# A change to a kernel

A Trainium2 kernel in Tile. Each change is traced through the code before it is run; then its result is given, and at the end why.

## The inputs

From the reference program:

~~~python
D_MODEL = 1024
BATCH = 1
SEQ = 1024
DEPTH = 1
HGRN_EXPAND = 128
HGRN_WIDTH = D_MODEL
HGRN_HEADS = HGRN_WIDTH // HGRN_EXPAND
HGRN_HEAD_V = HGRN_WIDTH // HGRN_HEADS
HGRN_CHUNK = 16
POOL_WINDOWS = (2, 4, 8, 16)
POOL_GROUPS = len(POOL_WINDOWS)
POOL_WIDTH = D_MODEL
POOL_GROUP_DIM = POOL_WIDTH // POOL_GROUPS
D_FF = 4 * D_MODEL
IN_COLS = 4 * HGRN_WIDTH + POOL_WIDTH + 2 * D_MODEL
DEEPNORM_ALPHA = (2.0 * DEPTH) ** 0.25
DEEPNORM_BETA = (8.0 * DEPTH) ** -0.25
LN_EPS = 1e-5
RMS_EPS = 1e-6
kernel_name = "hgrn2_multiscale_pool_gated_hybrid_deepnorm"
_drawn_inputs = setup_inputs
def setup_inputs(seed: int = 0) -> dict:
    key = jax.random.key(seed)
    ks = jax.random.split(key, 15)
    f32 = jnp.float32
    nrm = lambda k, s: jax.random.normal(k, s, f32)
    return {
        "x": nrm(ks[0], (BATCH, SEQ, D_MODEL)),
        "w_in": nrm(ks[1], (DEPTH, D_MODEL, IN_COLS)) * D_MODEL ** -0.5,
        "lb_logits": nrm(ks[2], (DEPTH + 1, HGRN_WIDTH)) * 0.5,
        "hgrn_norm_g": 1.0 + 0.05 * nrm(ks[3], (DEPTH, HGRN_WIDTH)),
        "w_a": nrm(ks[4], (DEPTH, HGRN_WIDTH, D_MODEL)) * HGRN_WIDTH ** -0.5,
        "w_pool": nrm(ks[5], (DEPTH, POOL_GROUPS, POOL_GROUP_DIM, POOL_GROUP_DIM)) * POOL_GROUP_DIM ** -0.5,
        "pool_scale": 1.0 + 0.05 * nrm(ks[6], (DEPTH, POOL_WIDTH)),
        "w_out": nrm(ks[7], (DEPTH, D_MODEL, D_MODEL)) * (D_MODEL ** -0.5) * DEEPNORM_BETA,
        "ln1_g": 1.0 + 0.05 * nrm(ks[8], (DEPTH, D_MODEL)),
        "ln1_b": 0.02 * nrm(ks[9], (DEPTH, D_MODEL)),
        "w_up": nrm(ks[10], (DEPTH, D_MODEL, D_FF)) * D_MODEL ** -0.5,
        "w_down": nrm(ks[11], (DEPTH, D_FF, D_MODEL)) * (D_FF ** -0.5) * DEEPNORM_BETA,
        "ln2_g": 1.0 + 0.05 * nrm(ks[12], (DEPTH, D_MODEL)),
        "ln2_b": 0.02 * nrm(ks[13], (DEPTH, D_MODEL)),
    }
def setup_inputs(seed=0):
    import zlib
    import numpy as np
    out = dict(_drawn_inputs(seed))
    spreads = {}
    factors = {'lb_logits': 6.24, 'hgrn_norm_g': 8.0, 'pool_scale': 4.593, 'ln1_b': 2.727, 'ln2_b': 2.755}
    for name, (base, spread) in spreads.items():
        noise = np.random.default_rng([zlib.crc32(name.encode()), seed]).standard_normal(out[name].shape)
        drawn = base * np.exp(spread * noise) if base else spread * noise
        out[name] = __import__('jax').numpy.asarray(drawn.astype(out[name].dtype))
    for name, factor in factors.items():
        out[name] = (out[name] * factor).astype(out[name].dtype)
    return out
~~~

## The kernel

This version passes the check below. Parts that the changes do not touch are left out, as marked.

~~~python
import math
from contextlib import ExitStack, contextmanager, nullcontext
import concourse.bass as bass
import concourse.tile as tile
from concourse import mybir
from concourse.masks import make_identity
from concourse._compat import with_exitstack
F32 = mybir.dt.float32
F32R = mybir.dt.float32r
U32 = mybir.dt.uint32
AF = mybir.ActivationFunctionType
ALU = mybir.AluOpType
_TC = dict(schedule_with_timeline_sim=True)
P = 128
S = 1024
D = 1024
FF = 4096
KT = D // P
HEADS = 8
HALF = 512
CH = HALF // P
SUB = 16
NB = HALF // SUB
HALO = 16
LINE = 16
NW = 10
PRIO_LAST = 3000
QUARTER = HALF // 2
PRIO = 60
IDLE_PRODUCTS = 12
WINDOWS = (2, 4, 8, 16)
ALPHA = 2.0 ** 0.25
LN_EPS = 1e-5
RMS_EPS = 1e-6
QSCALE = float(P) ** -0.5
PSUM = bass.MemoryType.PSUM
@with_exitstack
def tile_hybrid_block(
    ctx: ExitStack,
    tc: tile.TileContext,
    x: bass.AP,
    w_in: bass.AP,
    lb_logits: bass.AP,
    hgrn_norm_g: bass.AP,
    w_a: bass.AP,
    w_pool: bass.AP,
    pool_scale: bass.AP,
    w_out: bass.AP,
    ln1_g: bass.AP,
    ln1_b: bass.AP,
    w_up: bass.AP,
    w_down: bass.AP,
    ln2_g: bass.AP,
    ln2_b: bass.AP,
    out: bass.AP,
):
    nc = tc.nc
    V, A, G, PE = nc.vector, nc.scalar, nc.gpsimd, nc.tensor
    x2, out2 = x[0], out[0]
    w_in, w_a, w_out, w_up, w_down, w_pool = (
        t[0] for t in (w_in, w_a, w_out, w_up, w_down, w_pool)
    )
    const = ctx.enter_context(tc.tile_pool(name="const", bufs=1))
    pp = ctx.enter_context(tc.tile_pool(name="pp", bufs=4, space=PSUM))
    hd = ctx.enter_context(tc.tile_pool(name="hd", bufs=1, space=bass.MemoryType.DRAM))
    stat = ctx.enter_context(tc.tile_pool(name="stat", bufs=1))
    pad = ctx.enter_context(tc.tile_pool(name="pad", bufs=1, side="right"))
    G.memset(pad.tile([P, 24], F32, name="pad_top"), 0.0)
    rows_scope, w_scope = ExitStack(), ExitStack()
    act = ctx.enter_context(tc.tile_pool(name="act", bufs=28))
    seq = [0]
    def nm(s):
        seq[0] += 1
        return f"{s}_{seq[0]}"
    def act_tile():
        return act.tile([P, 2, HALF], F32R, tag="act", name=nm("act"))
    def ps_tile(tag="pj", bufs=4):
        return pp.tile([P, HALF], F32, tag=tag, name=nm("ps_" + tag), bufs=bufs)
    def f(t):
        return t.bitcast(F32)
    def mm3(ps, terms):
        n = len(terms)
        for i, (wh, wl, xh, xl) in enumerate(terms):
            PE.matmul(ps, wh, xh, start=i == 0, stop=False)
            PE.matmul(ps, wh, xl, start=False, stop=False)
            PE.matmul(ps, wl, xh, start=False, stop=i == n - 1)
    def split_act(src):
        t = act_tile()
        hi, lo = t[:, 0], t[:, 1]
        A.copy(hi, src)
        V.tensor_sub(lo, src, f(hi))
        return hi, lo
    def split(src, tile_of):
        hi, lo = tile_of(), tile_of()
        A.copy(hi, src)
        V.tensor_sub(lo, src, f(hi))
        return hi, lo
    def split_into(t, src):
        hi = A.copy(t[:, 0], src)
        return V.tensor_sub(t[:, 1], src, f(t[:, 0])), hi
    ident = const.tile([P, P], F32, name="ident")
    make_identity(nc, ident)
    cmask = const.tile([P, P], F32, name="cmask")
    G.memset(cmask, 1.0)
    G.affine_select(
        out=cmask, in_=cmask, compare_op=ALU.is_ge, fill=0.0, base=0,
        pattern=[[1, P]], channel_multiplier=-1,
    )
    eps_rms = const.tile([P, 1], F32, name="eps_rms")
    G.memset(eps_rms, RMS_EPS)
    eps_ln = const.tile([P, 1], F32, name="eps_ln")
    G.memset(eps_ln, LN_EPS)
    inv_n = const.tile([P, HALO], F32, name="inv_n")
    for i in range(HALO):
        G.memset(inv_n[:, i : i + 1], 1.0 / (i + 1))
    r = [None] * 8
    xp = {name: [None] * CH for name in ("a11", "a12", "a22", "s1", "s2", "s3", "s4")}
    made_last, made_hi = {}, {}
    @contextmanager
    def behind_parts(name):
        with tc.issue_after(made_last[name]), tc.issue_after(made_hi[name]):
            yield
    def transposed(tiles, off, kp, tag):
        ps = ps_tile(tag, 2)
        for c in range(CH):
            done = PE.transpose(ps[:, c * P : (c + 1) * P], tiles[c][:, off + kp * P : off + (kp + 1) * P], ident)
        return ps, done.ins
    def in_parts(name, kp, src):
        xp[name][kp] = act_tile()
        made_last[name], made_hi[name] = (i.ins for i in split_into(xp[name][kp], src))
    xt = [[None] * CH for _ in range(3)]
    def first_tokens(name, *tags):
        for kp in range(CH):
            ps, _ = transposed(r[:CH], HALF if name == "a12" else 0, kp, tags[kp % len(tags)])
            in_parts(name, kp, ps)
            A.copy(xt[name == "a12"][kp], ps)
    def second_tokens(name, *tags):
        a11, a12, s = xt
        turned = []
        for kp in range(CH):
            if name in ("s3", "a22"):
                ps, done = transposed(r[CH:], HALF if name == "a22" else 0, kp, tags[kp % len(tags)])
                turned.append(done)
            if name == "s3":
                V.tensor_sub(s[kp], a11[kp], ps)
# ... lines 146 to 153 left out
    def prod(ps, w, name, first):
        wh, wl = w
        for k in range(CH):
            th, tl = xp[name][k][:, 0], xp[name][k][:, 1]
            PE.matmul(ps, wh[:, k], th, start=first and k == 0, stop=False, skip_group_check=True)
            PE.matmul(ps, wh[:, k], tl, start=False, stop=False, skip_group_check=True)
            PE.matmul(ps, wl[:, k], th, start=False, stop=k == CH - 1, skip_group_check=True)
    def raw_tile():
        return wq.tile([P, CH, 2, P], F32, tag="raw", name=nm("raw"), bufs=2)
    def w_blocks(src, c1, c2, tile_of=raw_tile):
        raw = tile_of(), tile_of()
        def load(*which):
            for kh in range(2):
                rows_of = src[kh * HALF : (kh + 1) * HALF, :].rearrange("(k p) c -> p k c", p=P)
                if c2 == c1 + P and len(which) == 2:
                    done = nc.sync.dma_start(
                        out=raw[kh].rearrange("p k n c -> p k (n c)"), in_=rows_of[:, :, c1 : c1 + 2 * P]
                    )
                else:
                    for n in which:
                        c = (c1, c2)[n]
                        done = nc.sync.dma_start(out=raw[kh][:, :, n], in_=rows_of[:, :, c : c + P])
            return done
        return raw, load
    def loaded_blocks(*args):
        raw, load = w_blocks(*args)
        load(0, 1)
        return raw
    def w_tile():
        return wq.tile([P, CH, P], F32R, tag="w", name=nm("w"), bufs=NW)
    def w_part(src):
        return split(src, w_tile)
    def w_diff(a, b):
        t = wq.tile([P, CH, P], F32, tag="t", name=nm("t"), bufs=2)
        V.tensor_sub(t, a, b)
        return t
    n_c = [0]
    def c_wide(short=None):
        n_c[0] += short is None
        pool, n = (wq, 2) if (n_c[0] % 3 == 0 if short is None else short) else (ca, 4)
        return pool.tile([P, HALF + 2 * HALO], F32, tag="c", name=nm("c"), bufs=n)[:, : HALO + HALF]
    spare = []
    def c_tile(short=None):
        return spare.pop() if spare else c_wide(short)[:, HALO:]
    def c_soon():
        return c_tile(True)
    def c_late():
        return c_tile(False)
    def pair(raw, rooms, takes, pz_tag="pj", twin=False, pc_tag="pj"):
        b11, b12, b21, b22 = raw if len(raw) == 4 else (raw[kh][:, :, n] for kh in range(2) for n in range(2))
        c, ps = {}, {}
        def copied(room, ps):
            t = room()
            A.copy(t, ps)
            return t
        def added(t, ps):
            V.tensor_add(t, t, ps)
            return t
        def t3():
            c["t"] = w_diff(b22, b12)
            return w_part(c["t"])
        def t2():
            if not twin:
                V.tensor_add(c["t"], c["t"], b11)
            return w_part(c["t"])
        def t4():
            if not twin:
                V.tensor_sub(c["t"], b21, c["t"])
                return w_part(c["t"])
            V.tensor_add(c["t"], c["t"], b11)
            V.tensor_sub(b21, b21, c["t"])
            return w_part(b21)
        def t1():
            return w_part(w_diff(b12, b11))
        def p1(w):
            ps["a"] = ps_tile()
            prod(ps["a"], w, "a11", True)
            c[11] = copied(rooms[0], ps["a"])
        def p2(w):
            ps["c"] = ps_tile(pc_tag, 4 if pc_tag == "pj" else 2)
            prod(ps["c"], w, "a12", True)
        def p7(w):
            ps["z"] = ps_tile(pz_tag, 4 if pz_tag == "pj" else 2)
            prod(ps["z"], w, "s3", True)
            with tc.high_priority(PRIO):
                takes[0](added(c[11], ps["c"]))
                c[22] = copied(rooms[2], ps["z"])
        def p6(w):
            prod(ps["a"], w, "s2", False)
            with tc.high_priority(PRIO):
                c[21] = copied(rooms[1], ps["a"])
                if twin:
                    takes[2](added(c[21], ps["z"]))
        def p4(w):
            prod(ps["z"], w, "a22", False)
            if not twin:
                with tc.high_priority(PRIO):
                    takes[2](added(c[21], ps["z"]))
        def p5(w):
            prod(ps["a"], w, "s1", False)
            with tc.high_priority(PRIO):
                takes[3](added(c[22], ps["a"]))
        def p3(w):
            prod(ps["a"], w, "s4", False)
            with tc.high_priority(PRIO):
                takes[1](ps["a"])
        def t0():
            return w_part(b11)
        def b_21():
            return w_part(b21)
        def b_22():
            return w_part(b22)
# ... lines 266 to 275 left out
    def run(*pairs, made=(), behind=()):
        for i, steps in enumerate(zip(*pairs)):
            made_now = list(made[i]) if made else []
            if made_now:
                made_now.pop(0)()
            with tc.issue_after(made_last[behind[i]]) if behind and behind[i] else nullcontext():
                ws = [{operand: operand() for operand in operands} for operands, _ in steps]
            for n in range(len(ws[0])):
                if made_now:
                    made_now.pop(0)()
                for w, (_, products) in zip(ws, steps):
                    operand, product = products[n]
                    product(w[operand])
    def run_second(pairs, third):
        def later(name, tag=None, after=None):
            def made():
                with tc.issue_after(made_last[after]) if after else nullcontext():
                    second_tokens(name, tag)
            return made
# ... lines 295 to 304 left out
    def row_tile():
        return w_tile().rearrange("p k c -> p (k c)")
    def dram(name, width=HALF):
        return hd.tile([P, width], F32, tag=name, name=name)
    vd = [[dram(f"v{u}_{nh}", CH * HALF) for nh in range(2)] for u in range(2)]
    ca = ctx.enter_context(tc.tile_pool(name="ca", bufs=4, reuse_waits="tile"))
    wq = w_scope.enter_context(tc.tile_pool(name="wq", bufs=1, side="right", reuse_waits="tile"))
    with tc.tile_pool(name="xr", bufs=8, side="right", reuse_waits="tile") as xr:
        prm_r = xr.tile([32, P], F32, tag="prm", name="prm_r", bufs=1)
# ... lines 314 to 316 left out
        prm = const.tile([P, 32], F32, name="prm")
        ps = ps_tile("hg", 2)
        for _ in range(IDLE_PRODUCTS):
            PE.matmul(ps[:, P : 2 * P], ident, ident, start=True, stop=True)
        PE.transpose(ps[:, 0:32], prm_r, ident[0:32, 0:32])
        V.tensor_copy(prm, ps[:, 0:32])
        g_col, pscale = prm[:, 16:24], prm[:, 24:32]
        lb = const.tile([P, 8], F32, name="lb")
        one_lb = const.tile([P, 8], F32, name="one_lb")
        e01 = const.tile([P, 16], F32, name="e01")
# ... lines 327 to 334 left out
        x_rows = [xr.tile([P, CH, D], F32, name=f"x{u}", bufs=1) for u in range(2)]
        for t in range(8):
            r[t] = x_rows[t // CH][:, t % CH]
        xt[:] = (
            [xr.tile([P, HALF], F32, name=f"xt{i}", bufs=1) for i in range(CH)],
            [r[c][:, :HALF] for c in range(CH)], [r[c][:, HALF:] for c in range(CH)],
        )
        def load_x(u, w):
            rows_of = x2[u * HALF : (u + 1) * HALF, w].rearrange("(t p) c -> p t c", p=P)
            nc.sync.dma_start(out=x_rows[u][:, :, w], in_=rows_of)
        def act_rows():
            return [f(act_tile()) for _ in range(2)]
        def wide_rows():
            return [xr.tile([P, CH, HALF], F32, tag="b", name=nm("b"), bufs=1)]
        def raw_tile_rows():
            return [raw_tile().rearrange("p k n c -> p (k n c)").rearrange("p (k c) -> p k c", c=HALF) for _ in range(2)]
        def load_block(tiles, kh, nh, ks=None):
            n = CH // len(tiles)
            for i, t in enumerate(tiles):
                k0, k1 = ks or (i * n, i * n + n)
                rows_of = w_in[kh * HALF + k0 * P : kh * HALF + k1 * P, 2 * D + nh * HALF : 2 * D + (nh + 1) * HALF]
                nc.sync.dma_start(out=t[:, k0:k1] if ks else t, in_=rows_of.rearrange("(k p) c -> p k c", p=P))
        def rows_of_block(tiles):
            return [t[:, k] for t in tiles for k in range(CH // len(tiles))]
        blocks = b11, b22, b21, b12 = wide_rows(), raw_tile_rows(), act_rows(), act_rows()
        for k0, k1 in ((0, 1), (1, 2), (2, 4)):
            load_x(0, slice(k0 * P, k1 * P))
            load_block(b11, 0, 0, (k0, k1))
        load_x(0, slice(HALF, D))
        load_block(b21, 1, 0)
        load_x(1, slice(0, HALF))
        load_block(b22, 1, 1)
        load_block(b12, 0, 1)
        load_x(1, slice(HALF, D))
        b11, b22, b21, b12 = (rows_of_block(t) for t in blocks)
        def parts(rows):
            return [split(row, row_tile) for row in rows]
        def three(ps, w, name, k, c, first):
            t = slice(c * P, (c + 1) * P)
            th, tl = xp[name][k][:, 0, t], xp[name][k][:, 1, t]
            PE.matmul(ps, th, w[k][0], start=first, stop=False, skip_group_check=True)
            PE.matmul(ps, th, w[k][1], start=False, stop=False, skip_group_check=True)
            PE.matmul(ps, tl, w[k][0], start=False, stop=k == CH - 1, skip_group_check=True)
        chain = [ps_tile() for _ in range(CH)]
        def onto_chain(w, name, first, take):
            for k in range(CH):
                for c in range(CH):
                    three(chain[c], w, name, k, c, first and k == 0)
            with tc.high_priority(PRIO):
                for c in range(CH):
                    take(c, chain[c])
        def by_rows(w, name, take):
            for c in range(CH):
                ps = ps_tile("hg", 2)
                for k in range(CH):
                    three(ps, w, name, k, c, k == 0)
                with tc.high_priority(PRIO):
                    take(c, ps)
        def put(u, nh, c, t):
            nc.sync.dma_start(out=vd[u][nh].rearrange("p (c d) -> p c d", d=HALF)[:, c], in_=t)
        c11, c21, c22 = ([None] * CH for _ in range(3))
        taken = {}
        def copied(rooms, room):
            def take(c, ps):
                rooms[c] = room()
                A.copy(rooms[c], ps)
            return take
        def take_p2(c, ps):
            V.tensor_add(c11[c], c11[c], ps)
            put(0, 0, c, c11[c])
        def take_p4(c, ps):
            c21[c] = r[CH + c][:, HALF:]
            taken["a22", c] = V.tensor_add(c21[c], c22[c], ps).ins
        def take_p6(c, ps):
            made_last["p6"] = taken["s2", c] = V.tensor_add(c21[c], c21[c], ps).ins
            put(1, 0, c, c21[c])
        def take_p5(c, ps):
            V.tensor_add(c22[c], c22[c], ps)
            put(1, 1, c, c22[c])
        def take_p3(c, ps):
            t = c_soon()
            A.copy(t, ps)
            put(0, 1, c, t)
        first_tokens("a11", "tr", "tr", "hg", "hg")
        w = parts(b11)
        first_tokens("a12", "tr")
        onto_chain(w, "a11", True, copied(c11, c_late))
        with behind_parts("a11"):
            w = parts(b21)
# ... lines 424 to 457 left out
        onto_chain(w, "s4", False, take_p3)
    od = [[dram(f"o{h}_{u}") for u in range(2)] for h in range(HEADS)]
    ogd = [[dram(f"og{h}_{u}") for u in range(2)] for h in range(HEADS)]
    gad = [[dram(f"ga{j}_{u}") for u in range(2)] for j in range(8)]
    gbd = [[dram(f"gb{j}_{u}") for u in range(2)] for j in range(8)]
    pod = [[dram(f"po{j}_{u}") for u in range(2)] for j in range(8)]
    pbd = [[dram(f"pb{j}_{u}") for u in range(2)] for j in range(8)]
    osd = {name: [dram(f"{name}_{kp}") for kp in range(CH)] for name in ("s1", "s2", "s3", "s4")}
    merged = [[None] * KT for _ in range(2)]
    def raw_rows(src, k2, cc):
        raw = raw_tile().rearrange("p k n c -> p (k n c)").rearrange("p (k c) -> p k c", c=HALF)
        rows_of = src[k2 * P : (k2 + 2) * P, cc * HALF : (cc + 1) * HALF].rearrange("(k p) c -> p k c", p=P)
        nc.sync.dma_start(out=raw, in_=rows_of)
        return raw
    def loaded(src, tile_of):
        t = tile_of()
        nc.sync.dma_start(out=t, in_=src)
        return t
    def o_operand(name):
        where = dict(a11=lambda kp: od[kp][0], a12=lambda kp: od[kp + CH][0], a22=lambda kp: od[kp + CH][1])
        for kp in range(CH):
            src = where[name](kp) if name in where else osd[name][kp]
            xp[name][kp] = act_tile()
            split_into(xp[name][kp], loaded(src, c_tile))
    def o_sums(kp, tile_of=c_tile):
        a11, a21, a12, a22 = (loaded(od[k][u], tile_of) for k, u in ((kp, 0), (kp, 1), (kp + CH, 0), (kp + CH, 1)))
        V.tensor_add(a22, a21, a22)
        V.tensor_sub(a21, a11, a21)
        V.tensor_sub(a11, a22, a11)
        V.tensor_sub(a12, a12, a11)
        for name, t in zip(("s3", "s2", "s1", "s4"), (a21, a11, a22, a12)):
            nc.sync.dma_start(out=osd[name][kp], in_=t)
    hg_scope = ExitStack()
    hgp = hg_scope.enter_context(tc.tile_pool(name="hgp", bufs=1, reuse_waits="tile"))
    mg_scope = ExitStack()
    with tc.tile_pool(name="tmp", bufs=1, side="right", reuse_waits="tile") as tmp:
        starts = hgp.tile([P, NB // 2, SUB], F32, name="starts")
        G.memset(starts, 0.0)
        G.memset(starts[:, :, 0:1], 1.0)
        att = [hgp.tile([P, CH, P], F32, name=f"att{i}") for i in range(1)]
        for t in att:
            G.memset(t, 0.0)
        RINGS = dict(q=3, f=3, og=2, v=2, tA=2, tC=2, st=2)
        def tt(tag, dtype=F32):
            pool = tmp if tag in ("q", "f", "og", "v") else hgp
            return pool.tile([P, HALF], dtype, tag=tag, name=nm(tag), bufs=RINGS.get(tag, 1))
        def small(tag, shape, bufs=2):
            n = math.prod(shape[1:])
            t = hgp.tile([P, max(n, LINE)], F32, tag=tag, name=nm(tag), bufs=bufs)[:, :n]
            return t if len(shape) == 2 else t.rearrange("p (a b) -> p a b", b=shape[2])
        def head_inputs(h, behind=()):
            fs, qs = [None, None], [None, None]
            def room_f():
                fs[1] = tt("f")
                return fs[1]
            def take_f(u):
                def take(src):
                    t = fs[u] = fs[u] or tt("f")
                    A.activation(t, src, AF.Sigmoid)
                    A.activation(t, t, AF.Identity, bias=lb[:, h : h + 1], scale=one_lb[:, h : h + 1])
                return take
            def take_q(u):
                def take(src):
                    t = qs[u] = tt("q")
                    A.activation(t, src, AF.Sigmoid)
                    V.scalar_tensor_tensor(t, src, QSCALE, t, ALU.mult, ALU.mult)
                return take
            run(pair(
                loaded_blocks(w_in, h * P, D + h * P), (c_soon, c_late, room_f),
                (take_q(0), take_f(0), take_q(1), take_f(1)),
            ), behind=behind)
            return fs, qs
        def values(h, u):
            src = vd[u][h // CH].rearrange("p (c d) -> p c d", d=HALF)[:, :, h % CH * P : (h % CH + 1) * P]
            return loaded(src, lambda: tmp.tile([P, CH, P], F32, tag="v", name=nm("v"), bufs=RINGS["v"]))
        def output_gates(h):
            def take(dst, src=False):
                def put(t):
                    s = c_late() if src else t
                    A.activation(s, t, AF.Sigmoid)
                    nc.sync.dma_start(out=dst, in_=s)
                return put
            run(pair(
                loaded_blocks(w_in, 3 * D + h * P, 3 * D + (h + 1) * P), (c_soon, c_late, c_late),
                (take(ogd[h][0]), take(ogd[h + 1][0], True), take(ogd[h][1]), take(ogd[h + 1][1])),
            ))
        def gates(j):
            spare = j == KT - 1
            rooms = [lambda tag=tag: tt(tag) for tag in ("q", "f", "og")] if spare else (c_soon, c_late, c_late)
            def take(dst, src=None, more=None):
                def put(t):
                    s = (tt("v") if spare else c_late()) if src else t
                    more_of = loaded(more, lambda: tt("v")) if more is not None else None
                    A.activation(s, t, AF.Sigmoid)
                    if more_of is not None:
                        V.tensor_mul(s, s, more_of)
                    nc.sync.dma_start(out=dst if more is None else more, in_=s)
                return put
            more = pbd[j] if spare else (None, None)
            run(pair(
                loaded_blocks(w_in, 5 * D + j * P, 6 * D + j * P), rooms,
                (take(gad[j][0]), take(gbd[j][0], True, more[0]), take(gad[j][1]), take(gbd[j][1], False, more[1])),
            ))
        def pool_products(g):
            tags = iter(("q", "f", "og", "v") * 3)
            def room(dtype=F32):
                return tt(next(tags), dtype)
# ... lines 565 to 567 left out
            for u in range(2):
                pl = [split(loaded(pod[2 * g + i][u], room), row_tile) for i in range(2)]
                for i in range(2):
                    w = slice(i * P, (i + 1) * P)
                    j = 2 * g + i
                    t = room() if j == KT - 1 else loaded(gbd[j][u], room)
                    ps = ps_tile()
                    mm3(ps, [(wh[:, c, w], wl[:, c, w], *pl[c]) for c in range(2)])
                    if j == KT - 1:
# ... lines 577 to 580 left out
        def pooled(g):
            j, win = 2 * g, WINDOWS[g]
            def mean(c, u):
                for lo in (QUARTER, 0):
                    pv = c[:, lo : lo + HALO + QUARTER]
                    cur = pv
                    for lev in range(g + 1):
# ... lines 588 to 591 left out
                    n = HALO
                    if u == 0 and lo == 0:
                        n += win - 1
                        V.tensor_mul(cur[:, HALO:n], cur[:, HALO:n], inv_n[:, : win - 1])
                        V.tensor_sub(pv[:, HALO:n], cur[:, HALO:n], pv[:, HALO:n])
                    V.scalar_tensor_tensor(pv[:, n:], cur[:, n:], 1.0 / win, pv[:, n:], ALU.mult, ALU.subtract)
            def put(c, i, u):
                nc.sync.dma_start(out=pod[j + i][u], in_=c[:, HALO:])
            wide = [[None, None], [None, None]]
            before = small("bef", [P, HALO])
            def room(i, u):
                wide[i][u] = c_wide(False)
                return wide[i][u][:, HALO:]
            def first(c, i):
                G.memset(c[:, :HALO], 0.0)
                mean(c, 0)
                put(c, i, 0)
            def second(c, i):
                mean(c, 1)
                put(c, i, 1)
            def take_11(_):
                c = wide[0][0]
                A.copy(before, c[:, HALF:])
                first(c, 0)
            def take_21(_):
                c = wide[0][1]
                A.copy(c[:, :HALO], before)
                second(c, 0)
            def take_12(ps):
                c, c22 = c_wide(True), wide[1][1]
                A.copy(c[:, HALO:], ps)
                A.copy(c22[:, :HALO], c[:, HALF:])
                first(c, 1)
                second(c22, 1)
# ... lines 626 to 629 left out
        def blk(t):
            return t.rearrange("p (b s) -> p b s", s=SUB)
        def pairs_of(t):
            return t.rearrange("p (b e s) -> p b e s", e=2, s=SUB)
        def half64(t, e):
            return t.rearrange("p (c e b s) -> p c e b s", e=2, b=2, s=2 * SUB)[:, :, e]
        def bc(a, shape):
            return a.unsqueeze(len(a.shape)).to_broadcast(shape)
        def hgrn(h, u, ft, q, v, og, state):
            fd = tt("tA")
            for i in range(2):
                w = slice(i * QUARTER, (i + 1) * QUARTER)
                V.tensor_tensor_scan(fd[:, w], starts.rearrange("p b s -> p (b s)"), ft[:, w], 1.0, ALU.max, ALU.mult)
            k = ft
            A.activation(k, ft, AF.Identity, bias=cmask[:, P - 1 : P], scale=-1.0)
            r = tt("tC")
            for i in range(CH):
                w = slice(i * P, (i + 1) * P)
                V.reciprocal(r[:, w], fd[:, w])
            T = small("T", [P, NB])
            G.tensor_copy(T, blk(fd)[:, :, SUB - 1])
            T2 = T.rearrange("p (b e) -> p b e", e=2)
            p32 = small("p32", [P, CH, 4])
            p32f = p32.rearrange("p c b -> p (c b)")
            G.tensor_mul(p32f, T2[:, :, 0], T2[:, :, 1])
            p64 = small("p64", [P, CH, 2])
            p32p = p32f.rearrange("p (b e) -> p b e", e=2)
            G.tensor_mul(p64.rearrange("p c e -> p (c e)"), p32p[:, :, 0], p32p[:, :, 1])
            dec = small("dec", [P, CH])
            G.tensor_mul(dec, p64[:, :, 0], p64[:, :, 1])
            eq = small("eq", [P, CH, 4])
            G.memset(eq[:, :, 0:1], 1.0)
            G.tensor_copy(eq[:, :, 1], p32[:, :, 0])
            G.tensor_copy(eq[:, :, 2], p64[:, :, 0])
            G.tensor_mul(eq[:, :, 3], p64[:, :, 0], p32[:, :, 2])
            ek = small("ek", [P, CH, 4])
            G.memset(ek[:, :, 3:4], 1.0)
            G.tensor_copy(ek[:, :, 2], p32[:, :, 3])
            G.tensor_copy(ek[:, :, 1], p64[:, :, 1])
            G.tensor_mul(ek[:, :, 0], p64[:, :, 1], p32[:, :, 1])
            V.tensor_mul(q, q, fd)
            kc = tt("tD")
            V.tensor_mul(kc, k, r)
            kr = tt("tE")
            V.tensor_mul(blk(kr), blk(kc), bc(T, [P, NB, SUB]))
            A.copy(pairs_of(kc)[:, :, 0], pairs_of(kr)[:, :, 0])
            qc = tt("tF")
            A.copy(pairs_of(qc)[:, :, 1], pairs_of(q)[:, :, 1])
            V.tensor_mul(
                pairs_of(qc)[:, :, 0], pairs_of(q)[:, :, 0],
                bc(pairs_of(r)[:, :, 0, SUB - 1], [P, NB // 2, SUB]),
            )
            V.tensor_mul(pairs_of(q)[:, :, 1], pairs_of(q)[:, :, 1], bc(T2[:, :, 0], [P, NB // 2, SUB]))
            V.tensor_mul(pairs_of(kr)[:, :, 0], pairs_of(kr)[:, :, 0], bc(T2[:, :, 1], [P, NB // 2, SUB]))
            q64 = hgp.tile([P, CH, 2, 32], F32, tag="q64", name=nm("q64"))
            k64 = hgp.tile([P, CH, 2, 32], F32, tag="k64", name=nm("k64"))
            A.copy(q64[:, :, 0], half64(q, 1)[:, :, 0])
            V.tensor_mul(q64[:, :, 1], half64(q, 1)[:, :, 1], bc(p32[:, :, 2], [P, CH, 32]))
            A.copy(k64[:, :, 1], half64(kr, 0)[:, :, 1])
            V.tensor_mul(k64[:, :, 0], half64(kr, 0)[:, :, 0], bc(p32[:, :, 1], [P, CH, 32]))
            qi = tt("tA")
            b32 = lambda t: t.rearrange("p (b s) -> p b s", s=32)
            V.tensor_mul(b32(qi), b32(q), bc(eq.rearrange("p c b -> p (c b)"), [P, 16, 32]))
            ke = tt("tC")
            V.tensor_mul(b32(ke), b32(kr), bc(ek.rearrange("p c b -> p (c b)"), [P, 16, 32]))
            pt = ps_tile("tr", 2)
            for c in range(CH):
                PE.transpose(pt[:, c * P : (c + 1) * P], ke[:, c * P : (c + 1) * P], ident)
            ket = tt("tH")
            A.copy(ket, pt)
            ds = ps_tile("hg", 2)
            for c in range(CH):
                PE.matmul(ds[:, c * P : (c + 1) * P], ket[:, c * P : (c + 1) * P], v[:, c], start=True, stop=True)
            st = tt("st")
            for c in range(CH):
                o = st[:, c * P : (c + 1) * P]
                if state is None and c == 0:
                    V.tensor_copy(o, ds[:, 0:P])
                else:
                    prev = state[:, 3 * P :] if c == 0 else st[:, (c - 1) * P : c * P]
                    V.scalar_tensor_tensor(o, prev, dec[:, c : c + 1], ds[:, c * P : (c + 1) * P], ALU.mult, ALU.add)
            sc = ps_tile("hg", 2)
            for c in range(CH):
                w = slice(c * P, (c + 1) * P)
                PE.matmul(sc[:, w], kc[:, w], qc[:, w], start=True, stop=True)
            for c in range(CH):
                PE.matmul(
                    sc[0:64, c * P + 64 : (c + 1) * P],
                    k64[:, c].rearrange("p a b -> p (a b)"),
                    q64[:, c].rearrange("p a b -> p (a b)"),
                    start=True, stop=True,
                )
            for c in range(CH):
                for b in (0, 2):
                    lo = c * P + b * 32
                    PE.matmul(
                        sc[b * 32 : b * 32 + 32, lo + 32 : lo + 64],
                        kr[:, lo : lo + 32], q[:, lo + 32 : lo + 64], start=True, stop=True,
                    )
            at = att[(2 * h + u) % 1]
            V.copy_predicated(
                at, cmask.bitcast(U32).unsqueeze(1).to_broadcast([P, CH, P]),
                sc.rearrange("p (c t) -> p c t", t=P),
            )
            o = ps_tile("hg", 2)
            for c in range(CH):
                w = slice(c * P, (c + 1) * P)
                first = state is None and c == 0
                PE.matmul(o[:, w], at[:, c], v[:, c], start=True, stop=first)
                if not first:
                    prev = state[:, 3 * P :] if c == 0 else st[:, (c - 1) * P : c * P]
                    PE.matmul(o[:, w], qi[:, w], prev, start=False, stop=True)
            ss = small("ss", [P, CH])
            on = tt("tH")
            for c in range(CH):
                w = slice(c * P, (c + 1) * P)
                A.activation(on[:, w], o[:, w], AF.Square, accum_out=ss[:, c : c + 1])
            A.activation(ss, ss, AF.Sqrt, bias=eps_rms, scale=1.0 / P)
            V.reciprocal(ss, ss)
            for c in range(CH):
                w = slice(c * P, (c + 1) * P)
                A.activation(on[:, w], o[:, w], AF.Copy, scale=ss[:, c : c + 1])
            pt = ps_tile("tr", 2)
            for c in range(CH):
                PE.transpose(pt[:, c * P : (c + 1) * P], on[:, c * P : (c + 1) * P], ident)
            V.scalar_tensor_tensor(og, pt, g_col[:, h : h + 1], og, ALU.mult, ALU.mult)
            nc.sync.dma_start(out=od[h][u], in_=og)
            return st
        EXTRAS = {(h, 1): (("pooled", h),) for h in range(4)}
        EXTRAS[4, 1] = (("gates", 0),)
        EXTRAS[5, 1] = ("gates", 1), ("o_sums", 0)
        EXTRAS[6, 1] = ("gates", 2), ("o_sums", 1)
        EXTRAS[7, 0] = ("gates", 3), ("o_sums", 2)
        EXTRAS[7, 1] = (
            ("gates", 4), ("gates", 5), ("pool_products", 0), ("pool_products", 1), ("gates", 6),
            ("pool_products", 2), ("pool_products", 3), ("gates", 7),
        )
        nxt = head_inputs(0, (None, None, "p6", None, None))
        output_gates(0)
        for h in range(HEADS):
            fs, qs = nxt
            state = None
            for u in range(2):
                v, og = values(h, u), loaded(ogd[h][u], lambda: tt("og"))
                with tc.high_priority(PRIO_LAST) if (h, u) == (HEADS - 1, 1) else nullcontext():
                    state = hgrn(h, u, fs[u], qs[u], v, og, state)
                    if (h, u) == (HEADS - 1, 1):
                        tags = iter(("tD", "tE", "tF", "tC"))
                        o_sums(h - CH, lambda: tt(next(tags)))
                if h + 1 < HEADS and u:
                    nxt = head_inputs(h + 1)
                    if h % 2:
                        output_gates(h + 1)
                for what, j in EXTRAS.get((h, u), ()):
                    dict(gates=gates, pooled=pooled, pool_products=pool_products, o_sums=o_sums)[what](j)
        hg_scope.close()
        mg = mg_scope.enter_context(tc.tile_pool(name="mg", bufs=1, reuse_waits="tile"))
        def mg_tile(tag, bufs):
            return lambda: (pk[0] if tag == "ga" else mg).tile([P, HALF], F32, tag=tag, name=nm(tag), bufs=bufs)
        pk, parked, wo = [], {}, []
        def out_row(raw, tile_of):
            hi, lo = tile_of()
            A.copy(hi, raw)
            V.tensor_sub(lo, raw, f(hi))
            wo.append((hi, lo))
        def parts_of(tile_of):
            def two():
                t = tile_of()
                return t[:, 0], t[:, 1]
            return two
        def gated(j, u, park):
            def take(src):
                t = loaded(gad[j][u], mg_tile("ga", 12))
                V.tensor_mul(t, t, src)
                V.tensor_add(t, t, loaded(pbd[j][u], mg_tile("gb", 2)))
                if park:
                    parked[u, j] = t
                else:
                    merged[u][j] = split_act(t)
            return take
        def mg_raw():
            return mg.tile([P, CH, 2, P], F32, tag="raw", name=nm("raw"), bufs=3)
        def a_pair(p):
            raw = loaded_blocks(w_a, 2 * p * P, (2 * p + 1) * P, raw_tile if p % 2 else mg_raw)
            room = mg_tile("room", 4)
            takes = [gated(2 * p + i, u, p < 2) for u in range(2) for i in range(2)]
            return pair(raw, (c_tile, room, room), takes, "hg", True)
        def unpark(*which):
            for u, j in which:
                merged[u][j] = split_act(parked[u, j])
        def out_rows_of(*ks):
            for k in ks:
                out_row(loaded(w_out[k * P : (k + 1) * P, :HALF], mg_tile("gb", 2)), parts_of(act_tile))
        names = ("a11", "a12", "s3", "a22", "s2", "s1", "s4", None)
        two = [a_pair(p) for p in range(2)]
        def step(i):
            if names[i + 1]:
                o_operand(names[i + 1])
            run(*(p[i : i + 1] for p in two))
# ... lines 829 to 831 left out
    with tc.tile_pool(name="pk", bufs=1, side="right", reuse_waits="tile") as parking:
        pk.append(parking)
        for i in range(2, 7):
            step(i)
# ... lines 836 to 840 left out
        for i, after in enumerate(then):
# ... lines 842 to 845 left out
    rows = rows_scope.enter_context(tc.tile_pool(name="rows", bufs=8, reuse_waits="tile"))
    def stats(t, cc, st):
        V.bn_stats(st[:, cc], t[:, cc * HALF : (cc + 1) * HALF])
    def layer_norm(t, st, gamma, beta, fast=0):
        mv = stat.tile([P, 4], F32, tag="lmv", name=nm("lmv"), bufs=4)
# ... lines 851 to 853 left out
        if fast:
            parts = [slice(i, i + D // fast) for i in range(0, D, D // fast)]
            for w in parts:
                V.scalar_tensor_tensor(t[:, w], t[:, w], mean, gamma[:, w], ALU.subtract, ALU.mult)
# ... lines 858 to 863 left out
        A.activation(t, t, AF.Identity, bias=mv[:, 3:4], scale=rstd)
        V.tensor_mul(t, t, gamma)
        G.tensor_add(t, t, beta)
    def stat_tile():
        return stat.tile([P, 2, 6], F32, tag="lst", name=nm("lst"), bufs=8)
    def ln_params(tile_of, *srcs):
        out = []
        for src in srcs:
            out.append(tile_of())
            nc.scalar.dma_start(out=out[-1], in_=src.to_broadcast([P, D]))
        return out
    NP = FF // P // 2
    hid = [[hd.tile([P, HALF], F32, tag=f"h{i}_{s}", name=f"h{i}_{s}") for s in range(7)] for i in range(NP)]
    xd = [hd.tile([P, D], F32, tag=f"x{t}", name=f"x{t}") for t in range(8)]
    xt[0] = [c_tile() for _ in range(CH)]
    with tc.tile_pool(name="wo", bufs=1, side="right", reuse_waits="tile") as mp:
        st1 = [None] * 8
        g1, b1 = ln_params(lambda: f(act_tile()).rearrange("p a b -> p (a b)"), ln1_g, ln1_b)
        for k2 in range(0, KT, 2):
            raw = raw_rows(w_out, k2, 1)
            for k in range(2):
                n = len(wo)
                out_row(raw[:, k], (
                    (lambda: (row_tile(), row_tile())) if n < 10 else
                    parts_of(act_tile if n < 12 else lambda: mp.tile([P, 2, HALF], F32R, tag="wo", name=nm("wo"), bufs=4))
                ))
        def mix(t, cc):
            u, c = divmod(t, CH)
            if cc == 0:
                r[t] = rows.tile([P, D], F32, tag="rows", name=nm("r"))
                st1[t] = stat_tile()
                nc.sync.dma_start(out=r[t], in_=x2[t * P : (t + 1) * P, :])
            ps = ps_tile()
            w = slice(c * P, (c + 1) * P)
            mm3(ps, [(merged[u][k][0][:, w], merged[u][k][1][:, w], *wo[cc * KT + k]) for k in (0, 1, 2, 3, 4, 6, 5, 7)])
            rc = r[t][:, cc * HALF : (cc + 1) * HALF]
            V.scalar_tensor_tensor(rc, rc, ALPHA, ps, ALU.mult, ALU.add)
            stats(r[t], cc, st1[t])
            if cc == 1:
                layer_norm(r[t], st1[t], g1, b1, 2 if t >= 6 else 0)
                for i in range(2 if t == 7 else 1):
                    w = slice(i * HALF, (i + 1) * HALF) if t == 7 else slice(0, D)
                    nc.sync.dma_start(out=xd[t][:, w], in_=r[t][:, w])
        for cc in range(2):
# ... lines 908 to 915 left out
    M = 4
    def down_rows(b, out):
        rows_of = w_down[b * M * 2 * P : (b + 1) * M * 2 * P, :].rearrange("(n s p) c -> s p n c", s=2, p=P)
        def load(s, n, behind):
            with tc.issue_after(behind.ins):
                nc.sync.dma_start(out=out[s][:, n : n + 2], in_=rows_of[s][:, n : n + 2])
        return [lambda behind, s=s, n=n: load(s, n, behind) for s in range(2) for n in range(0, M, 2)]
    with tc.tile_pool(name="up", bufs=1, side="right", reuse_waits="tile") as up:
        n_c[0] = 0
        def c_wide(short=None):
            n_c[0] += 1
            pool, n = ((ca, 4), (up, 4), (ca, 4), (up, 4), (wq, 2))[n_c[0] % 5]
            return pool.tile([P, HALF + 2 * HALO], F32, tag="c", name=nm("c"), bufs=n)[:, : HALO + HALF]
        def up_raw_tile():
            return up.tile([P, CH, 2, P], F32, tag="raw", name=nm("raw"), bufs=2)
        def relu2(t, src):
            A.activation(t, src, AF.Relu)
            A.activation(t, t, AF.Square)
            return t
        def units(i, raw):
            h = [None] * 4
            def put(slot, t):
                nc.sync.dma_start(out=hid[i][slot], in_=t)
            def take(n):
                def take(src):
                    h[n] = relu2(c_tile() if n == 1 else src, src)
                return take
            def last(src):
# ... lines 944 to 958 left out
                put(6, s4)
            return pair(raw, (c_tile,) * 3, (take(0), last, take(2), take(3)), "hg", i < 2, "tr" if i == 2 else "pj")
        def up_blocks(i):
            return w_blocks(w_up, i * 2 * P, i * 2 * P + P, up_raw_tile if i % 2 else raw_tile)
# ... lines 963 to 967 left out
        run(pairs[0][:1])
        turned = second_tokens("s3", "tr", "hg")
        raw = [r[CH + n][:, :HALF].rearrange("p (k c) -> p k c", c=P) for n in range(4)]
        for kh, n in ((0, 0), (1, 0), (1, 1), (0, 1)):
# ... lines 972 to 983 left out
        fw = ctx.enter_context(tc.tile_pool(name="fw", bufs=1, reuse_waits="tile"))
        ws0 = [fw.tile([P, M, D], F32, tag="draw", name=nm("draw"), bufs=2) for _ in range(2)]
        for i in range(3, NP):
            raw, load = up_blocks(i)
            w_load = load(0, 1)
            if i == NP - 2:
                for part in down_rows(0, ws0):
                    part(w_load)
            run(units(i, raw))
        def high_low(tile_of):
            return tile_of(), tile_of()
# ... lines 995 to 999 left out
        def turn(ring):
            ring.append(ring.pop(0))
            return ring[-1]
        def add_to(t, n, ps):
            y = r[t][:, n * HALF : (n + 1) * HALF]
            if (t, n) not in touched:
                V.scalar_tensor_tensor(y, y, ALPHA, ps, ALU.mult, ALU.add)
                touched.add((t, n))
            else:
                V.tensor_add(y, y, ps)
        def quarters(ws, g):
            return [ws[s][:, g * 2 : g * 2 + 2, n * HALF : (n + 1) * HALF] for s in range(2) for n in range(2)]
        def parts(hi, lo, src):
            A.copy(hi, src)
            V.tensor_sub(lo, src, f(hi))
            return hi, lo
        steps = (
            ("p1", 0, 1, True, (0, 0)), ("p7", 5, 0, True, (1, 1)), ("p6", 2, 1, False, (1, 0)),
            ("p4", 3, 0, False, (1, 0)), ("p5", 4, 1, False, (1, 1)), ("p3", 6, 1, False, (0, 1)),
            ("p2", 1, 0, True, (0, 0)),
        )
        NBLK = NP // M
        banks = [[ps_tile() for _ in range(CH)], [ps_tile(tag, 2) for tag in ("hg", "hg", "tr", "tr")]]
        ws = ws0
        def down_operands(b, name, slot):
            ops = []
            for g in range(2):
# ... lines 1027 to 1038 left out
                src = dict(p1=b11, p2=b21, p7=t2[g], p6=t2[g], p4=t2[g], p5=t1, p3=b22)[name]
                ops.append((*parts(hh, hl, h), *parts(wh, wl, src)))
            return ops
        def down_tile(ops, chain, fresh, c):
            ps = banks[1 - chain][c]
            w = slice(c * P, (c + 1) * P)
            for n in range(M):
                hh, hl, wh, wl = (t[:, n % 2] for t in ops[n // 2])
                PE.matmul(ps, hh[:, w], wh, start=fresh and n == 0, stop=False, skip_group_check=True)
                PE.matmul(ps, hh[:, w], wl, start=False, stop=False, skip_group_check=True)
                PE.matmul(ps, hl[:, w], wh, start=False, stop=n == M - 1, skip_group_check=True)
            return ps
        def load_y(u):
            for t in range(u * CH, u * CH + CH):
                r[t] = (
                    f(act_tile()).rearrange("p a b -> p (a b)") if t < 7 else dr.tile([P, D], F32, tag="y7", name="y7")
                )
                nc.gpsimd.dma_start(out=r[t], in_=xd[t])
# ... lines 1057 to 1063 left out
    def last_norm(t):
        mv = stat.tile([P, 4], F32, tag="lmv", name=nm("lmv"), bufs=4)
# ... lines 1066 to 1068 left out
        else:
            junk = dr.tile([P, D], F32, tag="junk", name=nm("junk"))
# ... lines 1071 to 1074 left out
        n = 2 if t == CH - 1 else 1
        parts = [slice(i, i + D // n) for i in range(0, D, D // n)]
        for w in parts:
            op = ALU.subtract if t == CH - 1 else ALU.add
# ... lines 1079 to 1084 left out
    dr = ctx.enter_context(tc.tile_pool(name="dr", bufs=1, side="right", reuse_waits="tile"))
    hf.append(dr.tile([P, 2, HALF], F32, tag="hf", name=nm("hf")))
    load_y(1)
    for b in range(NBLK):
# ... lines 1089 to 1091 left out
        if last:
            for ring in (dh, dw):
                t = fw.tile([P, M, 2, HALF], F32R, tag="draw", name=nm("dx"), bufs=2)
                ring[:0] = [(t[:, n], t[:, n + 1]) for n in (0, 2)]
        for i, (name, slot, chain, fresh, (u, nh)) in enumerate(steps):
            if b == 0 and i == 0:
                continue
            if i == 2 and not last:
                ws_nxt = [(fw if b % 2 else dr).tile([P, M, D], F32, tag="draw", name=nm("draw"), bufs=2) for _ in range(2)]
                draws = down_rows(b + 1, ws_nxt)
            if i > 2 and not last and draws:
                draws.pop(0)(h_load[0])
            if i == 2 and last:
                g2, b2 = ln_params(lambda: dr.tile([P, D], F32, tag="ln", name=nm("ln"), bufs=2), ln2_g, ln2_b)
# ... lines 1106 to 1126 left out
_INS = [
# ... lines 1128 to 1130 left out
_OUTS = [((1, 1024, 1024), "float32")]
def kernel(**inputs):
# ... lines 1133 to 1139 left out
    for name in _INS:
        a = _np.ascontiguousarray(inputs[name])
        arrays[f"in_{name}_dram"] = a
        args.append(nc.dram_tensor(f"in_{name}_dram", a.shape, _mybir.dt.from_np(a.dtype), kind="ExternalInput").ap())
    for i, (shape, dtype) in enumerate(_OUTS):
        dt = _mybir.dt.from_np(_np.dtype(dtype))
        args.append(nc.dram_tensor(f"out_{i}_dram", shape, dt, kind="ExternalOutput").ap())
# ... lines 1147 to 1152 left out
~~~

## The check

Each version is built for the chip and then run in the instruction-level simulator with its race detector on. The run must end, and the outputs must be finite and agree with the reference within bounds. A version can fail by a data race, a semaphore race, a deadlock, NaN or inf, wrong values, a read of memory that it has not written, or a refusal by the build. The simulator fills memory that was never written with NaN and refuses most reads of bytes that still belong to an earlier tile. Tile gives a tile its slot at its first write; tiles of one tag take their slots in the order in which the code first writes them, while other ready work may be reordered; a deadlock over slots is found when the kernel is built.

## Change 1, to the kernel above

~~~diff
--- before.py
+++ after.py
@@ -709,23 +709,19 @@
                     prev = state[:, 3 * P :] if c == 0 else st[:, (c - 1) * P : c * P]
                     V.scalar_tensor_tensor(o, prev, dec[:, c : c + 1], ds[:, c * P : (c + 1) * P], ALU.mult, ALU.add)
             sc = ps_tile("hg", 2)
+            def score(part, lo, keys, queries):
+                PE.matmul(sc[part : part + 32, lo : lo + queries.shape[-1]], keys, queries, start=True, stop=True)
             for c in range(CH):
-                w = slice(c * P, (c + 1) * P)
-                PE.matmul(sc[:, w], kc[:, w], qc[:, w], start=True, stop=True)
-            for c in range(CH):
-                PE.matmul(
-                    sc[0:64, c * P + 64 : (c + 1) * P],
-                    k64[:, c].rearrange("p a b -> p (a b)"),
-                    q64[:, c].rearrange("p a b -> p (a b)"),
-                    start=True, stop=True,
-                )
+                for b in range(4):
+                    lo = c * P + b * 32
+                    score(b * 32, lo, kc[:, lo : lo + 32], qc[:, lo : lo + 32])
             for c in range(CH):
                 for b in (0, 2):
                     lo = c * P + b * 32
-                    PE.matmul(
-                        sc[b * 32 : b * 32 + 32, lo + 32 : lo + 64],
-                        kr[:, lo : lo + 32], q[:, lo + 32 : lo + 64], start=True, stop=True,
-                    )
+                    score(b * 32, lo + 32, kr[:, lo : lo + 32], q[:, lo + 32 : lo + 64])
+            for c in range(CH):
+                for b in range(2):
+                    score(b * 32, c * P + 64, k64[:, c, b], q64[:, c].rearrange("p a b -> p (a b)"))
             at = att[(2 * h + u) % 1]
             V.copy_predicated(
                 at, cmask.bitcast(U32).unsqueeze(1).to_broadcast([P, CH, P]),
~~~

### Trace

1. The diff has one hunk, inside `hgrn`, in these parts.
 (a) New helper `score(part, lo, keys, queries)`: one matmul into `sc[part : part + 32, lo : lo + queries.shape[-1]]`, `start=True, stop=True`.
 (b) The four 128x128 products `kc[:, w]` by `qc[:, w]` become sixteen 32-wide products at partitions 0/32/64/96 of `sc`.
 (c) The four `k64`/`q64` products with 64 output partitions become eight with 32 output partitions, and move behind the `kr`/`q` products.
 (d) The eight `kr`/`q` products keep their operands and output places and go through `score`.
 Touched: PSUM tile `sc` (tag "hg", 2 bufs, one bank), SBUF reads of `kc`, `qc`, `kr`, `q`, `k64`, `q64`. No tag, ring or DMA changes. The reader `V.copy_predicated(at, cmask..., sc...)` is unchanged.

2. Are the helper's shapes legal? `score(b * 32, lo, kc[:, lo : lo + 32], qc[:, lo : lo + 32])` has K=128, M=32, N=32. Output `sc[b*32 : b*32+32, lo : lo+32]` is [32, 32]. First trip: c=0, b=0, partitions 0..31, columns 0..31. Middle trip: c=1, b=2, lo=192, partitions 64..95, columns 192..223. Last trip: c=3, b=3, lo=480, partitions 96..127, columns 480..511, inside the 512-column bank. Output start 96 is new, since the old narrow products began at 0 and 64. The Trainium skill's TensorE page puts column tiles at 0/32/64/96 by the output's start partition, so 96 is allowed.

3. The `kr` products: c=0, b=0 gives `sc[0:32, 32:64]` from `kr[:, 0:32]` and `q[:, 32:64]`; c=0, b=2 gives `sc[64:96, 96:128]` from `kr[:, 64:96]` and `q[:, 96:128]`; c=3, b=2 has lo=448 and columns 480..511. These are the old outputs exactly.

4. The `k64` products: `k64` is [P, CH, 2, 32], so `k64[:, c, b]` is [P, 32], and `q64[:, c].rearrange("p a b -> p (a b)")` is [P, 64]. Output for c=0, b=0 is `sc[0:32, 64:128]`; for b=1 `sc[32:64, 64:128]`; for c=3, b=1 `sc[32:64, 448:512]`. The old stationary operand flattened (a, b), so index a*32+b went to partition a*32+b. Taking a=0 to partitions 0..31 and a=1 to 32..63 is the same placement. Both halves of each operand are written before: `k64[:, :, 1]` by `A.copy`, `k64[:, :, 0]` by `V.tensor_mul`, and `q64` likewise.

5. Does the changed order or the many `start=True` products harm accumulation? Each `start=True` clears written-bits over the bank for its quadrant, but not data. Every product is a complete group with `stop=True`, and no later product in `sc` adds with `start=False`. The new regions are disjoint: the diagonal blocks, blocks (0,1) and (2,3), and the columns 64..127 of rows 0..63. The old code needed the second and third loops after the first because they overwrote it; nothing overlaps now, so order is free.

6. Could two column tiles collide in one bank? All operands start at SBUF partition 0 with K=128, so every product spans all row groups. The PSUM page warns about different row tiles in one bank; different column tiles may share a bank on disjoint partitions. No PSUM collision follows.

7. Which elements of `sc` are written now? Per 128-column chunk, by 32-row key block and 32-column query block:
 key rows 0..31: columns 0..31 (diagonal), 32..63 (`kr`), 64..127 (`k64`): all.
 key rows 32..63: columns 32..63 and 64..127. Columns 0..31 are not written.
 key rows 64..95: columns 64..95 and 96..127. Columns 0..63 are not written.
 key rows 96..127: columns 96..127 only. Columns 0..95 are not written.
 Ten of sixteen blocks are written; six are not. In all four chunks that is 24 blocks of 32x32 words. Previously `PE.matmul(sc[:, w], kc[:, w], qc[:, w], ...)` wrote all sixteen.

8. Does the causal result need those six blocks? `cmask` starts at 1.0, and `affine_select` with `pattern=[[1, P]], channel_multiplier=-1, compare_op=ALU.is_ge` keeps column minus partition >= 0. Every block with a nonzero mask lies on or above the diagonal, and all ten are written. Inside a diagonal block the whole 32x32 is written. The kept numbers therefore equal the old ones, and `at` below the diagonal holds the zeros of `G.memset(t, 0.0)`. The values selected are right.

9. Are the six blocks read all the same? The source operand is `sc.rearrange("p (c t) -> p c t", t=P)`: [128, 4, 128], every word of the bank, with no slicing by mask. The mask selects what is stored in `at`; it does not narrow the source access pattern. The instruction reads, for example, `sc[96:128, 0:32]` although it drops the result.

10. Whose bytes are those? `sc = ps_tile("hg", 2)` is a new tile on a ring of two banks. For each call the "hg" tiles are `ds`, `sc`, `o`. Three tiles on two slots rotate, and `sc` takes a slot that an earlier "hg" tile used: in the first call tiles from the projection phase (`by_rows` uses `ps_tile("hg", 2)`, and the first "hg" tile is the one `prm_r` is transposed into); later calls find the previous call's `o` there, which the products of `at` and `v` filled on all 128 partitions and 512 columns. The slot passes to `sc` at its first write, the product on `sc[0:32, 0:32]`, but bytes that no product of `sc` writes still carry the earlier tile's data. Nothing between `ps_tile` and `copy_predicated` memsets `sc`.

11. Could an intervening write cover them? The lines between are the three loops and `at = att[(2 * h + u) % 1]`. Matmuls set written-bits across a quadrant's 32 partitions per column, but each output here already has 32 partitions and no data outside its own columns changes. In quadrant 3, columns 0..95 of chunk 0 get neither data nor bits. So the first `copy_predicated`, in `hgrn(0, 0, ...)`, reads bytes not written under `sc`. The check refuses such a read; if a bank had never been used, its content would be NaN, equally unwritten.

12. Remaining places: no left-out lines fall within this stretch, which is printed whole. Slots and SBUF space are unchanged. `at` is read only after the predicated copy.

13. Ranking: operand legality, block placement, bank sharing and selected values all close. What stands is the full-tile read in `copy_predicated` over 24 unwritten blocks, met on every schedule at the first head. The one doubt is whether a predicated read counts masked-off source words; if it does not, the numbers are right and the version passes. The forecast is a refused read of unwritten or stale bytes of `sc`.

Verdict before the run: it reads memory that it has not written, or goes out of bounds (chance of passing: 14 in 100).

### Result

The version read memory that it had not written, or went out of bounds.

~~~text
RuntimeError: Attempt to read data for psum tensor ps_hg_207_1380 (id: 42) accessed memory that's potentially conflicting with
  - ps_hg_96_625 (line 78, id: 33)
~~~

## Trying a fix

Steps 7, 9 and 10 found it: `ps_hg_207_1380` (id 42) fits `sc`, whose unwritten blocks `copy_predicated` reads, and `ps_hg_96_625` (line 78, id 33) is the earlier "hg" tile there. Every word needs a write under `sc`; one fill keeps the reader whole and the products narrow.

~~~diff
--- before.py
+++ after.py
@@ -710,4 +710,5 @@
                     V.scalar_tensor_tensor(o, prev, dec[:, c : c + 1], ds[:, c * P : (c + 1) * P], ALU.mult, ALU.add)
             sc = ps_tile("hg", 2)
+            V.memset(sc, 0.0)
             def score(part, lo, keys, queries):
                 PE.matmul(sc[part : part + 32, lo : lo + queries.shape[-1]], keys, queries, start=True, stop=True)
~~~

The fill writes all 512 fp32 columns on 128 partitions before the products, so the 24 omitted blocks hold zero. `start=True` clears bits, not data, and overwrites its own output, so no fill survives where a score is kept. No tile or space is added. The new risk is the first write of `sc` moving to VectorE, which must wait for the ring's slot; the order of the tiles is unchanged, so a slot deadlock looks unlikely. Chance of passing: 90 in 100.

The patched version passed the check.

The run confirms that writing all of `sc` before its products satisfies the reader; the patched version was not run on a chip. The patch cures the undefined read and keeps every narrow product. It gives up a start of the products at the free slot: in each of 16 calls they wait for a full-bank fill. "Every word needs a write" is too strong: `copy_predicated` in four row blocks, columns from `b * 32`, would read written words alone.

## Why change 1 failed

The rule comes from the check and the failing run: most reads of bytes that still belong to an earlier tile are refused, and this read by `copy_predicated` is among them. `cmask` limits what is stored, not what is read. Before the change, `PE.matmul(sc[:, w], kc[:, w], qc[:, w], ...)` wrote every word of `sc`.

By the code only the checker objects. A chip would read leftovers and discard them (not run).

The trace in hindsight. Steps 7, 9 and 10 hold and decided it. Recounted: 4 + 3 + 2 + 1 = 10 written blocks per chunk, 6 unwritten, 24 in four chunks.

The failing run settles the doubt left in step 13: the simulator counts source words that the predicate masks off. It also shows that bytes of an earlier tile, not NaN, were met, the alternative left in step 11. Steps 2, 4, 5 and 6 on placement and bank sharing are consistent with the patched version, which keeps the same `score` helper and passes.

To carry over. When a full-tile product is replaced by only the blocks a mask keeps, compare the written blocks with the source pattern of each later reader: a predicated copy here reads the whole tile, so skipped blocks need an initial write under that tile, or the reader must be narrowed to the written blocks.
